# A change to a kernel

A Trainium2 kernel in raw Bass. Each change is traced through the code before it is run; then its result is given, and at the end why.

## The inputs

From the reference program:

~~~python
D_MODEL = 2048
BATCH = 1
SEQ = 128
DEPTH = 2
DEC_BATCH = 1
DEC_SEQ = 128
PAST_LEN = 128
GRID_W = 64
HEAD_DIM = 128
N_Q_HEADS = D_MODEL // HEAD_DIM
N_KV_HEADS = 4
Q_PER_KV = N_Q_HEADS // N_KV_HEADS
ATTN_WIDTH = N_Q_HEADS * HEAD_DIM
KV_WIDTH = N_KV_HEADS * HEAD_DIM
WINDOW = 128
BLOCK = 128
ROPE_BASE = 10000.0
SSD_WIDTH = 2 * D_MODEL
SSD_HEADDIM = 64
N_SSD_HEADS = SSD_WIDTH // SSD_HEADDIM
D_STATE = 128
N_SSD_GROUPS = 8
HEADS_PER_GROUP = N_SSD_HEADS // N_SSD_GROUPS
SSD_CHUNK = 128
D_CONV = 5
BC_WIDTH = N_SSD_GROUPS * D_STATE
CONV_WIDTH = SSD_WIDTH + 2 * BC_WIDTH
EPS = 1e-6
IN_SPLITS = (ATTN_WIDTH, KV_WIDTH, KV_WIDTH, ATTN_WIDTH, CONV_WIDTH, SSD_WIDTH, N_SSD_HEADS, N_SSD_HEADS, D_MODEL, D_MODEL)
IN_WIDTH = 19584
kernel_name = 'bidir_ssd_swa_hybrid_dit_step'
~~~

The reference program's inputs, by name, type and shape:

~~~text
x_prompt: float32 [1, 128, 2048]
x_sample: float32 [1, 128, 2048]
c: float32 [1, 2048]
cache_k: float32 [1, 2, 128, 4, 128]
cache_v: float32 [1, 2, 128, 4, 128]
state_ssm_fwd: float32 [1, 2, 64, 64, 128]
state_ssm_bwd: float32 [1, 2, 64, 64, 128]
c_ctx: float32 [2048]
norm_g: float32 [2, 2048]
w_mod: float32 [2, 2048, 6144]
b_mod: float32 [2, 6144]
w_in: float32 [2, 2048, 19584]
conv_w: float32 [2, 5, 6144]
conv_b: float32 [2, 6144]
attn_sink: float32 [2, 16]
a_log_fwd: float32 [2, 64]
a_log_bwd: float32 [2, 64]
dt_bias_fwd: float32 [2, 64]
dt_bias_bwd: float32 [2, 64]
d_skip: float32 [2, 64]
ssd_norm_g: float32 [2, 4096]
w_pa: float32 [2, 2048, 2048]
w_ps: float32 [2, 4096, 2048]
w_out: float32 [2, 2048, 2048]
final_norm_g: float32 [2048]
~~~

## The kernel

This version passes the check below. Parts that the changes do not touch are left out, as marked.

~~~python
from contextlib import ExitStack
import concourse.bass as bass
# ... lines 3 to 9 stand in the diff
P = 128
D_MODEL = 2048
DEPTH = 2
TOK = 128
HEAD_DIM = 128
# ... lines 15 to 17 left out
SSD_WIDTH = 2 * D_MODEL
HP = 64
NH = SSD_WIDTH // HP
NG = 8
HG = NH // NG
D_STATE = 128
# ... lines 24 to 29 stand in the diff
IN_SPLITS = (D_MODEL, KV_WIDTH, KV_WIDTH, D_MODEL, SSD_WIDTH + 2 * BC_WIDTH, SSD_WIDTH, 2 * NH, D_MODEL, D_MODEL)
C_Q, C_K, C_V, C_ZA, C_XBC, C_ZS, C_DT, C_GA, C_GS = [sum(IN_SPLITS[:i]) for i in range(9)]
C_BC = C_XBC + SSD_WIDTH
IN_WIDTH = sum(IN_SPLITS)
PH_DT = 0
# ... lines 35 to 44 left out
U_PS = U_SSD + NG
U_KV = U_PS + 4
U_Q = U_KV + 1
U_PA = U_Q + 4
U_OUT = U_PA + 4
# ... lines 50 to 56 stand in the diff
MOD_CHUNKS = tuple((layer, col) for layer, cols in ((0, (0, 2, 1, 3)), (0, (4, 5)), (1, (0, 2, 1, 3)), (1, (4, 5))) for col in cols)
FIRST_TILES = 4 * KT
def tiles_after():
    k = {}
    for layer in range(DEPTH):
# ... lines 62 to 79 left out
HOLDS = dict([(n, ("half", i)) for i, n in enumerate(LOAD_OF_HALF)] + [(n, ("tile", i)) for i, n in enumerate(LOAD_OF_TILE)])
# ... lines 81 to 83 left out
def constants():
    import numpy as np
    k = np.zeros((P, K_WIDTH), np.float32)
    t = np.arange(P)
    k[:, K_ID:K_ID + P] = np.eye(P)
    k[:, K_U:K_U + P] = t[:, None] <= t[None, :]
    k[:, K_L:K_L + P] = t[:, None] >= t[None, :]
    half = HEAD_DIM // 4
    freqs = (np.float32(10000.0) ** (-np.arange(half, dtype=np.float32) / np.float32(half))).astype(np.float32)
    for sec, pos in enumerate((t // 64, t % 64)):
        ang = pos.astype(np.float32)[:, None] * freqs[None, :]
        for hf, sign in enumerate((-1.0, 1.0)):
# ... lines 96 to 103 stand in the diff
    for j in range(4):
        for s in range(2):
            k[32 * j + s, K_MOD + 2 * j + s] = 1.0
    return k
class Chain:
    def __init__(self, eng, sem):
        self.eng, self.sem, self.n = eng, sem, 0
    def link(self, ins):
        ins.then_inc(self.sem, 1)
        self.n += 1
        return self.n
    def wait(self, n=None):
        self.eng.wait_ge(self.sem, self.n if n is None else n)
# ... lines 117 to 121 left out
def build(nc, a, o):
    with ExitStack() as ctx:
        def sb(name, shape, dt=F32):
            return ctx.enter_context(nc.sbuf_tensor(name, shape, dt))
# ... lines 126 to 129 left out
        hT_h = sb("hT_h", [P, KT, 256], F32R)
        hT_l = sb("hT_l", [P, KT, 256], F32R)
        Z = sb("Z", [P, 2, 32, 256], F32R)
# ... lines 133 to 135 left out
        raw = sb("raw", [P, SLOTS, 2 * N])
        w_h = sb("w_h", [P, 4, 2, N], F32R)
        w_l = sb("w_l", [P, 4, 2, N], F32R)
        X = sb("X", [P, 4096])
        x2 = X[:].rearrange("p (s n) -> p s n", s=2)
        xc = X[:, 0:1024]
# ... lines 142 to 155 stand in the diff
        yo = part(512)
        yo_b = part(512)
        stload = part(1024).rearrange("p (d t n) -> p d t n", d=2, t=4)
# ... lines 159 to 164 stand in the diff
        rows = part(512).rearrange("p (t n) -> p t n", t=4)
        sq_dump = part(2048)
        dtz, dte, dtu, dtd, dtv = [part(256) for _ in range(5)]
        arow, dtb = [part(2 * NH) for _ in range(2)]
        kT = part(1536, 0).rearrange("p (g b n) -> p g b n", g=4, b=3)
        vA = part(1536).rearrange("p (b n) -> p b n", b=3)
        qt = part(1024).rearrange("p (s n) -> p s n", s=2)
        qT = part(1024).rearrange("p (s h n) -> p s h n", s=2, h=4)
        Pc = part(512).rearrange("p (h n) -> p h n", h=4)
        Pl = part(1024).rearrange("p (h n) -> p h n", h=4)
        kraw = Pc.rearrange("p h n -> p (h n)")
# ... lines 176 to 195 stand in the diff
        modsb = sb("modsb", [P, 256])
        chw = sb("chw", [P, 320])
        sink = sb("sink", [P, N_Q])
        mcol = sb("mcol", [P, 2, 2, KT])
        SA = sb("SA", [P, NQ, NH])
        H = sb("H", [P, 2, 2, P], F32R)
        half_exp = sb("half_exp", [P, 2])
        ss = sb("ss", [P, 2])
        rstd = sb("rstd", [P, 2])
        sm = sb("sm", [P, 6, 8])
        PM = ctx.enter_context(nc.psum_tensor("PM", [P, 4, 512], F32))
        A = ctx.enter_context(nc.psum_tensor("A", [P, 4, 512], F32))
# ... lines 208 to 217 left out
        def s_(name):
            if name not in S:
                S[name] = sem(name)
            return S[name]
        me = [None]
        DMA = 16
# ... lines 224 to 237 left out
        def hi_half(act, c, i, n=N):
# ... lines 239 to 242 left out
            act.activation(w_h[:, k % RING, :, 0:n], half_raw(k, n), ACT.Copy).then_inc(hi_ready, 1)
        def lo_half(dve, c, i, n=N):
            k = 8 * c + i
            dve.wait_ge(hi_ready, k + 1)
            dve.tensor_tensor(w_l[:, k % RING, :, 0:n], half_raw(k, n),
                              w_h[:, k % RING, :, 0:n].bitcast(F32), ALU.subtract).then_inc(lo_ready, 1)
        def mm_half(pe, c, i, kind, par, hi=None, lo=None, last=7, n=N):
            pe.wait_ge(lo_ready, 8 * c + i + 1 + CR)
            mm = None
            for kk in range(2):
# ... lines 253 to 255 left out
                if kind == "tok":
                    for s in range(2):
# ... lines 258 to 260 left out
                        pe.matmul(out, hi[:, kt, tk], wh, start=bank_first, stop=False, skip_group_check=True)
                        pe.matmul(out, hi[:, kt, tk], wl, start=False, stop=False, skip_group_check=True)
                        mm = pe.matmul(out, lo[:, kt, tk], wh, start=False, stop=en, skip_group_check=True)
                elif kind == "ch":
                    for t in range(4):
                        out = PM[:, 2 * par + t // 2, (t % 2) * 256:(t % 2 + 1) * 256]
                        cs = slice(t * P, (t + 1) * P)
                        pe.matmul(out, wh[:, cs], hi[:, kt], start=st and t % 2 == 0, stop=False, skip_group_check=True)
                        pe.matmul(out, wh[:, cs], lo[:, kt], start=False, stop=False, skip_group_check=True)
                        mm = pe.matmul(out, wl[:, cs], hi[:, kt], start=False, stop=en, skip_group_check=True)
            mm.then_inc(w_used, 1)
        def mod_tile(pe, m):
# ... lines 273 to 277 left out
            for j in range(4):
                mm = pe.matmul(A[32 * j:32 * j + 32, 3, 0:256], cond[:, kt, :],
                               raw[:, n % SLOTS, j * 256:(j + 1) * 256], start=kt == 0, stop=kt == KT - 1, skip_group_check=True)
            mm.then_inc(mod_used, 1)
        def mod_evac(act, q):
            act.wait_ge(mod_used, KT * (q + 1))
            act.wait_ge(s_("modsb_read"), q)
            act.activation(modsb[:], A[:, 3, 0:256], ACT.Copy).then_inc(s_("mod_evac"), 1)
        def mod_cols(pe, q):
            pe.wait_ge(s_("mod_evac"), q + 1)
            pe.wait_ge(s_("modsb_read"), q)
            for c in range(2):
                mm = pe.matmul(A[:, 2, c * 8:(c + 1) * 8], modsb[:, c * P:(c + 1) * P], cst[:, K_MOD:K_MOD + 8],
                               start=c == 0, stop=True, skip_group_check=True)
            mm.then_inc(s_("mod_cols"), 1)
        def mod_scale(dve, q, cols_done):
# ... lines 294 to 296 left out
            dve.tensor_tensor(mcol[:, :, w, 8 * half:8 * half + 8].rearrange("p s (j c) -> p c j s", c=2),
                              A[:, 2, 0:16].rearrange("p (c j s) -> p c j s", c=2, s=2),
                              modcol[:, layer, w, 8 * half:8 * half + 8].rearrange("p (j c) -> p c j", c=2)
                              .unsqueeze(3).to_broadcast([P, 2, 4, 2]), ALU.add).then_inc(s_("modsb_read"), 1)
        def mod_gate(dve, q, half, layer):
            dve.wait_ge(s_("mod_evac"), q + 1)
            dve.wait_ge(s_("gbias_loaded"), (layer + 1) * 8 * DMA)
            dve.tensor_tensor(modg[:, half], modsb[:], gbias[:, half], ALU.add).then_inc(s_("modsb_read"), 1)
# ... lines 305 to 308 left out
        def wait_alone(eng, semaphore, value):
            eng.wait_ge(semaphore, value)
            eng.sem_inc(wait_passed, 1)
# ... lines 312 to 368 left out
        def _(pe):
# ... lines 370 to 378 left out
            def transpose(out, in_):
                return pe.transpose(out, in_, ident[0:in_.shape[0], 0:in_.shape[0]])
            def fp32(out, lhsT, rhs, start, stop=True):
                return pe.matmul(out, lhsT, rhs, start=start, stop=stop, skip_group_check=True)
            pe.wait_ge(s_("const_loaded"), DMA)
# ... lines 384 to 388 left out
            def layer(L, more):
# ... lines 390 to 418 left out
                for i in range(8):
                    if i % 2 == 0:
                        pe.wait_ge(s_("hT_ready"), L * 4 + i // 2 + 1)
                    mm_half(pe, base + PH_DT, i, "tok", 0, hT_h, hT_l, n=2 * NH)
# ... lines 423 to 426 left out
                def log_decays():
                    pe.wait_ge(s_("dA_ready"), L + 1)
                    fp32(A[:, 1, 0:256].rearrange("p (d s n) -> p d s n", d=2, s=2)[:, 0], Umat, SA[:, 8:10, :], True)
                    fp32(A[:, 1, 0:256].rearrange("p (d s n) -> p d s n", d=2, s=2)[:, 1], Lmat, SA[:, 10:12, :], False)
                    fp32(A[:, 1, 256:384].rearrange("p (d n) -> p d n", d=2), one.to_broadcast([P, P]),
                         SA[:, 8:12:2, :], False).then_inc(s_("acs_ready"), 1)
                    for ds in range(4):
                        for w in range(2):
                            mm = fp32(A[NH * w:NH * w + NH, 2, ds * P:(ds + 1) * P], SA[:, 8 + ds, :], (Umat, Lmat)[ds // 2], ds == 0)
                    mm.then_inc(s_("acsT_done"), 1)
                pe.wait_ge(s_("h32_ready"), L * 4 + 4)
                for j, st in enumerate(({}, {0: [log_decays]})):
# ... lines 439 to 441 left out
                def cb(q):
# ... lines 443 to 446 left out
                    if q >= 4:
                        pe.wait_ge(s_(("cb_even", "cb_odd")[q % 2]), L * 4 + (q - 4) // 2 + 1)
                    for s in range(2):
                        fp32(A[:, q % 4, s * P:(s + 1) * P], BC[:, q, s * P:(s + 1) * P], BC[:, NG + q, s * P:(s + 1) * P], s == 0)
                    fp32(A[:, q % 4, 256:384], BC[:, q, 0:P], ident, False).then_inc(s_("cb_done"), 1)
                def states_T(q):
                    if q == 0:
                        pe.wait_ge(s_("cb_even"), L * 4 + 4)
                        pe.wait_ge(s_("cb_odd"), L * 4 + 4)
# ... lines 456 to 462 left out
                def decay(q, h):
                    if h == 0:
                        pe.wait_ge(s_("H_ready"), L + 1)
                        pe.wait_ge(s_("ST_ready"), L * NG + q + 1)
# ... lines 467 to 479 stand in the diff
                    if q:
                        pe.wait_ge(s_("y_read"), L * NG + q)
                    for d in range(2):
                        mm = fp32(A[:, d, :], BC[:, NG + q, P:256], ST[:, d, :], True)
# ... lines 484 to 491 left out
                def y_diag(q, h):
# ... lines 493 to 495 left out
                    pe.wait_ge(s_("M_ready"), (L * NG + q) * HG + h + 1)
                    for s in range(2):
                        mm = fp32(A[:, s, h * HP:(h + 1) * HP], E[h % 4][:, 0, s, :], xt[:, s, h * HP:(h + 1) * HP], h == 0)
# ... lines 499 to 510 left out
                def final_states(q):
                    pe.wait_ge(s_("exp_done"), (L * NG + q) * HG + HG)
# ... lines 513 to 521 left out
                def ssd_steps(q):
# ... lines 523 to 525 left out
                    for h in range(HG):
# ... lines 527 to 551 left out
                def k_T():
# ... lines 553 to 556 left out
                    for b, src in enumerate((kraw, qt[:, 1], qt[:, 0])):
# ... lines 558 to 648 left out
        def _(act):
            me[0] = "act"
            ch = Chain(act, act_chain)
            F = ACT
            def halves(c, steps, first=0, n_halves=8, n=N):
                for i in range(n_halves):
                    hi_half(act, c, i, n)
                    for step in steps.get(first + i, ()):
# ... lines 657 to 664 stand in the diff
            act.activation(cond[:, :, 0:2].rearrange("p k s -> p s k"), A[:, 0, 96:128].rearrange("p (s k) -> p s k", s=2), F.Silu)\
                .then_inc(s_("cond_ready"), 1)
            act.activation(modcol[:].rearrange("p l w k -> p (l w k)"), A[:, 0, 0:96], F.Copy).then_inc(s_("modcol_ready"), 1)
            end_phase(act)
            def layer(L, more):
                base = L * CHUNKS
                def squares_x():
# ... lines 672 to 675 left out
                    for s in range(2):
                        if s:
                            ch.wait()
                        ch.link(act.activation(sq_dump, x2[:, s], F.Square, accum_out=ss[:, s:s + 1]))
                    ch.wait()
                    act.activation(sm[:, 0, 0:2], ss[:], F.Copy).then_inc(s_("ss_ready"), 1)
                    ch.reset()
                def params():
                    act.wait_ge(s_("rows_T"), L + 1)
                    act.activation(chw[:], A[:, 3, 0:320], F.Copy).then_inc(s_("chw_ready"), 1)
                    act.wait_ge(s_("small_loaded"), (L + 1) * 5 * DMA)
                    act.activation(arow, arow, F.Exp).then_inc(s_("arow_exp"), 1)
                def h_hi(q):
                    act.wait_ge(s_("h32_ready"), L * 4 + q + 1)
                    act.activation(hT_h[:, 4 * q:4 * q + 4].rearrange("p k n -> p (k n)"), h32[q % 2], F.Copy)\
# ... lines 691 to 704 left out
                    h_start()
                halves(base + PH_DT, {3: [] if L == 0 else [h_start], 6: [params]}, n=2 * NH)
                def dt_exp():
                    act.wait_ge(s_("dt_abs"), L + 1)
                    act.activation(dte, dtd, F.Exp, scale=-1.0).then_inc(s_("dt_exp"), 1)
# ... lines 710 to 715 stand in the diff
                    chunk_done(act, base + PH_BC + k)
                    act.wait_ge(s_("chw_ready"), L + 1)
                    act.wait_ge(s_("conv_silu"), L * 12 + k + ONE)
                    for t in range(4):
                        mm = act.activation(xc[:, t * 256:(t + 1) * 256].rearrange("p (s n) -> p s n", s=2),
                                            psum_sub(k % 2, t), F.Identity,
                                            bias=taps(5, 32 + 4 * k + t), scale=taps(2, 32 + 4 * k + t))
                    mm.then_inc(s_("conv_center"), 1)
                def bc_silu(k):
                    act.wait_ge(s_("conv_done"), L * 12 + k + 1 + ONE)
                    act.activation(BC[:, 4 * k:4 * k + 4, :].rearrange("p t n -> p (t n)"), xc, F.Silu)\
                        .then_inc(s_("conv_silu"), 1)
                def H_hi():
                    act.wait_ge(s_("acsT_done"), L + 1)
                    act.activation(H[:].rearrange("p d s n -> p (d s n)"), A[:, 2, :], F.Copy).then_inc(s_("H_hi"), 1)
                def decays():
# ... lines 732 to 738 stand in the diff
                    halves(base + PH_BC + j * 2, st)
                    halves(base + PH_BC + j * 2 + 1, st, first=8)
                def cb_odd(q):
                    act.wait_ge(s_("cb_done"), L * NG + q + 1)
                    act.activation(BC[:, q, :], A[:, q % 4, 0:256], F.Copy)
                    act.activation(Bt(q), A[:, q % 4, 256:384], F.Copy).then_inc(s_("cb_odd"), 1)
                def ST_copy(q):
                    act.wait_ge(s_("stT_done"), L * NG + q + 1)
                    act.activation(ST[:], A[:, 2:4, :], F.Copy).then_inc(s_("ST_ready"), 1)
# ... lines 748 to 751 left out
                    act.activation(zs[:], PM[:, 2:4, :], F.Silu).then_inc(bank_free[1], 1)
                def xt_evac(q):
                    act.wait_ge(s_("xt_T"), L * NG + q + 1)
                    if q:
                        act.wait_ge(s_("yD_ready"), L * NG + q)
# ... lines 757 to 762 stand in the diff
                    for d in range(2):
                        for s in range(2):
                            mm = act.activation(E[h % 4][:, d, s, :], A[:, 2 + h % 2, (2 * d + s) * P:(2 * d + s + 1) * P],
                                                F.Exp, bias=SA[:, 2 * d + s, q * HG + h:q * HG + h + 1])
                    mm.then_inc(s_("exp_done"), 1)
                def y_hi(q):
                    act.wait_ge(s_("yT_done"), L * NG + q + 1)
                    src = A[:, 0:2, :] if q == NG - 1 else PM[:, 2:4, :]
                    for t in range(4):
                        mm = act.activation(yT_h[:, q * 4 + t, :], src[:, t // 2, (t % 2) * 256:(t % 2 + 1) * 256], F.Copy,
                                            scale=chw[:, 288 + q * 4 + t:289 + q * 4 + t])
                    mm.then_inc(s_("y_hi"), 1)
                def stores(q):
                    act.wait_ge(s_("stf_done"), L * NG + q + 1)
                    act.activation(xw[:], A[:, 2:4, :], F.Copy).then_inc(s_("st_stored"), 1)
                def squares(q):
                    act.wait_ge(s_("yz_ready"), L * NG + q + 1)
                    for s in range(2):
                        if s:
                            ch.wait()
                        ch.link(act.activation(E[0].rearrange("p d s n -> p (d s n)"), y[:, s], F.Square, accum_out=ss[:, s:s + 1]))
                    ch.wait()
                    act.activation(sm[:, 0, 0:2], ss[:], F.Copy).then_inc(s_("yss_ready"), 1)
                def ssd_steps(q):
                    st = {0: [lambda: ST_copy(q)], 1: [lambda: z_silu(q)], 3: [lambda: xt_evac(q)], 13: [lambda: stores(q)]}
                    for h in range(HG):
# ... lines 789 to 792 left out
                def conv(g):
# ... lines 794 to 798 left out
                    for t in range(4):
                        mm = act.activation(xc[:, t * 256:(t + 1) * 256].rearrange("p (s n) -> p s n", s=2),
                                            psum_sub(0, t), F.Identity,
                                            bias=taps(5, 4 * g + t), scale=taps(2, 4 * g + t))
                    mm.then_inc(s_("conv_center"), 1)
                def silu(g):
                    act.wait_ge(s_("conv_done"), L * 12 + 4 + g + 1)
                    ins = act.activation(xc, xc, F.Silu)
                    ins.then_inc(s_("xc_ready"), 1)
                    act.wait_ge(s_("xc_ready"), L * NG + g + 1)
                    act.sem_inc(s_("conv_silu"), 1)
# ... lines 810 to 818 left out
                ssd_body(0, {3: [lambda: center(3)], 5: [lambda: bc_silu(3), lambda: end_phase(act)], 8: [lambda: cb_odd(1)], 10: [lambda: cb_odd(3)],
                             12: [lambda: cb_odd(5)], 14: [lambda: cb_odd(7)]})
# ... lines 821 to 823 left out
                def sigmoid(c, use):
                    chunk_done(act, c)
                    act.wait_ge(s_("sg_used"), L * 8 + use)
                    act.wait_ge(s_("y_part"), (L + 1) * NG * HG)
                    act.activation(sg[:], PM[:, 0:2, :], F.Sigmoid).then_inc(s_("sg_ready"), 1)
                    act.wait_ge(s_("sg_ready"), L * 8 + use + 1)
                    act.sem_inc(bank_free[0], 1)
# ... lines 831 to 846 left out
                def k_evac():
                    after_phase(act, L, 5)
                    chunk_done(act, base + PH_KV)
                    act.activation(qt[:, 0], PM[:, 0], F.Copy).then_inc(s_("kc_ready"), 1)
                def kT_evac():
                    act.wait_ge(s_("k_T"), L + 1)
                    act.activation(kT[:].rearrange("p g b n -> p b g n"),
                                   A[:, 0:3, :].rearrange("p b (g n) -> p b g n", g=4), F.Copy).then_inc(s_("kT_ready"), 1)
                    chunk_done(act, base + PH_KV + 1)
                    act.wait_ge(s_("kv_loaded"), (L + 1) * 2 * DMA)
                    act.activation(vA[:, 2], PM[:, 2], F.Copy)
                    act.activation(vA[:, 1], PM[:, 3], F.Copy).then_inc(bank_free[1], 1)
# ... lines 859 to 863 left out
                def q_evac(g):
                    chunk_done(act, base + PH_Q + g * 2)
                    act.wait_ge(s_("q_T"), L * 4 + g + ONE)
                    act.activation(qt[:, 0], PM[:, 0], F.Copy).then_inc(s_("qc_ready"), 1)
                def qT_evac(g):
                    act.wait_ge(s_("q_T"), L * 4 + g + 1 + ONE)
                    act.wait_ge(s_("scores_done"), L * 4 + g + ONE)
                    act.activation(qT[:].rearrange("p s h n -> p s (h n)"), A[:, 0:2, :], F.Copy).then_inc(s_("qT_ready"), 1)
                def soft(g):
# ... lines 873 to 877 left out
                    for h in range(4):
                        act.activation(Pl[:, h], A[:, h // 2, (h % 2) * 256:(h % 2 + 1) * 256], F.Exp,
                                       bias=sm[:, 1, 4 + h:5 + h], scale=SCALE, accum_out=sm[:, 2, 4 + h:5 + h])
                    act.activation(sm[:, 4], sm[:, 3], F.Exp).then_inc(s_("exps_done"), 1)
                def attn_steps(q):
                    G = L * 4 + q
                    def pT_evac():
                        act.wait_ge(s_("p_T"), G + 1 + ONE)
                        act.activation(PT[:], A[:, 0:3, :], F.Copy).then_inc(s_("PT_ready"), 1)
# ... lines 887 to 889 left out
                    def a_hi():
                        act.wait_ge(s_("a_read"), G + 1 + ONE)
                        act.activation(aT_h[:, span(q * 4, 4), :],
                                       zaT.rearrange("p (k n) -> p k n", k=4), F.Copy).then_inc(s_("a_hi"), 1)
# ... lines 894 to 903 left out
                def m_hi(q):
                    act.wait_ge(s_("m_T"), L * 4 + q + 1 + ONE)
                    act.activation(mT_h[:, span(q * 4, 4), :],
                                   m_banks(q).rearrange("p b (k n) -> p (b k) n", k=2), F.Copy).then_inc(s_("m_hi"), 1)
# ... lines 908 to 937 left out
            for s in range(2):
                if s:
                    ch.wait()
                ch.link(act.activation(arena[:, 2048:4096], x2[:, s], F.Square, accum_out=ss[:, s:s + 1]))
            ch.wait()
            act.activation(sm[:, 0, 0:2], ss[:], F.Copy).then_inc(s_("ss_ready"), 1)
        @block.vector
        def _(dve):
# ... lines 946 to 952 left out
            def tt(out, a_, b_, op):
                return dve.tensor_tensor(out, a_, b_, op)
            dve.sem_inc(bank_free[0], 1)
            dve.sem_inc(bank_free[1], 1)
# ... lines 957 to 959 left out
            def rope(src, out):
# ... lines 961 to 972 left out
                ch.wait()
                return tt(out, out, rtmp, ALU.add)
            tap_done = {}
            def conv_taps(par, tile, which=(0, 1, 3, 4)):
# ... lines 977 to 980 left out
                for j in which:
                    d = j - 2
                    lo_, hi_ = max(0, -d), TOK - max(0, d)
                    for t, (acc, u) in enumerate(at):
                        if j > 0:
                            ch.wait(tap_done[t])
                        o_ = acc[:, :, lo_:hi_]
                        ins = dve.scalar_tensor_tensor(out=o_, in0=u[:, :, lo_ + d:hi_ + d], scalar=taps(j, tile + t),
                                                       in1=o_, op0=ALU.mult, op1=ALU.add)
                        if not (j == 4 and t == 3):
                            tap_done[t] = ch.link(ins)
                if which[-1] == 4:
                    ins.then_inc(bank_free[par], 1)
            def layer(L, more):
                base, ub = L * CHUNKS, L * USES
                def norm_x():
                    after_phase(dve, L, 0)
                    dve.wait_ge(s_("rstd_ready"), L + 1)
                    for s in range(2):
                        ins = dve.tensor_scalar(x2[:, s], x2[:, s], rstd[:, s:s + 1], None, ALU.mult)
                    ins.then_inc(s_("xn_ready"), 1)
                def params():
                    dve.wait_ge(s_("arow_exp"), L + 1)
                    dve.tensor_scalar(arow, arow, -1.0, None, ALU.mult).then_inc(s_("arow_ready"), 1)
                def mod_gamma(q, layer_of):
                    hs = slice(8 * (MOD_CHUNKS[q][1] % 2), 8 * (MOD_CHUNKS[q][1] % 2) + 8)
                    dve.wait_ge(s_("modsb_read"), q + 1)
                    ch.link(dve.scalar_tensor_tensor(out=mcol[:, :, 1, hs], in0=mcol[:, :, 1, hs], scalar=1.0,
                                                     in1=modcol[:, layer_of, 2, hs].unsqueeze(1).to_broadcast([P, 2, 8]),
                                                     op0=ALU.add, op1=ALU.mult))
                    ch.wait()
                def h(q):
# ... lines 1013 to 1015 left out
                    for t in range(4):
                        for s in range(2):
                            at = t * 256 + s * P
                            kt = 4 * q + t
                            ins = dve.tensor_scalar(h32[q % 2][:, at:at + P],
                                                    PM[:, 2 * (q % 2) + t // 2, at % 512:at % 512 + P],
                                                    mcol[:, s, 1, kt:kt + 1], mcol[:, s, 0, kt:kt + 1], ALU.mult, ALU.add)
                    ins.then_inc(s_("h32_ready"), 1)
                    dve.wait_ge(s_("hT_hi"), L * 4 + q + 1)
                    hs = hT_h[:, 4 * q:4 * q + 4].rearrange("p k n -> p (k n)")
                    tt(hT_l[:, 4 * q:4 * q + 4].rearrange("p k n -> p (k n)"), h32[q % 2], hs.bitcast(F32), ALU.subtract)\
# ... lines 1027 to 1044 left out
                halves(base + PH_DT, {3: [] if L == 0 else [h_start], 7: [params]}, n=2 * NH)
                def dt_abs():
                    chunk_done(dve, base + PH_DT)
                    z4 = dtz.rearrange("p (s n) -> p s n", s=2)
                    ch.link(tt(z4, A[:, 0, 0:256].rearrange("p (s n) -> p s n", s=2),
                               dtb.unsqueeze(1).to_broadcast([P, 2, 2 * NH]), ALU.add))
                    ch.wait()
                    dve.scalar_tensor_tensor(out=dtd, in0=dtz, scalar=-1.0, in1=dtz, op0=ALU.mult, op1=ALU.max).then_inc(s_("dt_abs"), 1)
                def dt_u():
                    dve.wait_ge(s_("dt_exp"), L + 1)
                    dve.tensor_scalar(dtu, dte, 1.0, None, ALU.add).then_inc(s_("dt_u"), 1)
                def dt_end():
                    dve.wait_ge(s_("dt_u"), L + 1)
                    ch.link(dve.tensor_scalar(dtd, dtu, -1.0, None, ALU.add))
                    ch.wait()
                    ch.link(tt(dte, dte, dtd, ALU.subtract))
                    dve.wait_ge(s_("dt_ln"), L + 1)
                    ch.link(dve.reciprocal(dtu, dtu))
                    ch.wait()
                    ch.link(tt(dte, dte, dtu, ALU.mult))
                    ch.link(dve.scalar_tensor_tensor(out=dtz, in0=dtz, scalar=0.0, in1=dtv, op0=ALU.max, op1=ALU.add))
                    ch.wait()
                    dt_v = SA[:, 4:8, :].rearrange("p (d s) n -> p s d n", d=2)
# ... lines 1068 to 1073 stand in the diff
                    ins.then_inc(s_("dA_ready"), 1)
                    end_phase(dve)
                    end_phase(dve)
                def conv_bc(k):
                    dve.wait_ge(s_("conv_center"), L * 12 + k + 1)
                    conv_taps(k % 2, 32 + 4 * k)
                    dve.wait_ge(bank_free[k % 2], ub + U_BC + k // 2 + 2)
                    dve.sem_inc(s_("conv_done"), 1)
                def cumulative():
                    dve.wait_ge(s_("acs_ready"), L + 1)
                    ch.link(dve.tensor_scalar(SA[:, 0:4, :].rearrange("p q n -> p (q n)"), A[:, 1, 0:256], -1.0, None, ALU.mult))
                    ch.wait()
                    tt(SA[:, 12:14, :], A[:, 1, 256:384].rearrange("p (d n) -> p d n", d=2), SA[:, 0:4:2, :], ALU.add)\
                        .then_inc(s_("tail_ready"), 1)
                def H_lo():
                    dve.wait_ge(s_("H_hi"), L + 1)
                    Hl = H[64:128].rearrange("p d s n -> p (d s n)")
                    tt(Hl, A[64:128, 2, :], Hl.bitcast(F32), ALU.subtract).then_inc(s_("H_ready"), 1)
# ... lines 1092 to 1097 stand in the diff
                    halves(base + PH_BC + j * 2, st)
                    halves(base + PH_BC + j * 2 + 1, st, first=8)
                ch.reset()
                def cb_even(q):
# ... lines 1102 to 1119 stand in the diff
                    for d, to in enumerate((yo, yo_b)):
                        ins = tt(to.rearrange(hv, h=HG), A[:, d, :].rearrange(hv, h=HG),
                                 SA[:, 14 + d, q * HG:(q + 1) * HG].unsqueeze(2).to_broadcast([P, HG, HP]), ALU.mult)
                    ins.then_inc(s_("yoff_read"), 1)
                    dve.wait_ge(s_("yoff_read"), L * NG + q + 1)
                    ch.link(tt(yo, yo, yo_b, ALU.add))
                def add_y(q):
                    G = L * NG + q
                    dve.wait_ge(s_("yD_ready"), G + 1)
                    dve.wait_ge(s_("y_part"), G * HG + HG)
                    tt(y[:], y[:], A[:, 0:2, :], ALU.add).then_inc(s_("y_read"), 1)
                    dve.wait_ge(s_("y_read"), G + 1)
                    ch.link(tt(y[:, 1], y[:, 1], yo, ALU.add))
                    ch.wait()
                    dve.wait_ge(bank_free[1], ub + U_SSD + q + 2)
                    tt(y[:], y[:], zs[:], ALU.mult).then_inc(s_("yz_ready"), 1)
                def scale_y(q):
                    dve.wait_ge(s_("yrstd_ready"), L * NG + q + 1)
                    for s in range(2):
                        ins = dve.tensor_scalar(y[:, s], y[:, s], rstd[:, s:s + 1], None, ALU.mult)
                    ins.then_inc(s_("yn_ready"), 1)
                def y_lo(q):
                    dve.wait_ge(s_("y_hi"), L * NG + q + 1)
                    src = A[:, 0:2, :] if q == NG - 1 else PM[:, 2:4, :]
                    for t in range(4):
                        ins = dve.scalar_tensor_tensor(out=yT_l[:, q * 4 + t, :], in0=src[:, t // 2, (t % 2) * 256:(t % 2 + 1) * 256],
                                                       scalar=chw[:, 288 + q * 4 + t:289 + q * 4 + t],
                                                       in1=yT_h[:, q * 4 + t, :].bitcast(F32), op0=ALU.mult, op1=ALU.subtract)
                    ins.then_inc(s_("yT_read"), 1)
                def ssd_steps(q):
                    st = {3: [lambda: y_off(q)], 14: [lambda: add_y(q)]}
                    if q:
                        st[1] = [lambda: scale_y(q - 1)]
# ... lines 1153 to 1158 stand in the diff
                    conv_taps(0, 4 * g, (0, 1))
                def conv_2(g):
                    conv_taps(0, 4 * g, (3, 4))
                    dve.wait_ge(bank_free[0], ub + U_SSD + g + 2)
                    dve.sem_inc(s_("conv_done"), 1)
# ... lines 1164 to 1170 left out
                ssd_body(0, {4: [lambda: conv_bc(3)], 5: [lambda: end_phase(dve)], 7: [lambda: cb_even(0)], 9: [lambda: cb_even(2)],
                             11: [lambda: cb_even(4)], 13: [lambda: cb_even(6)]})
# ... lines 1173 to 1175 left out
                def gate_s(q):
# ... lines 1177 to 1180 left out
                    ins = tt(x2[:, :, cs], PM[:, 2:4, :], sg[:], ALU.mult)
                    ins.then_inc(s_("sg_used"), 1)
                    dve.wait_ge(s_("sg_used"), L * 8 + q + 1 + ONE)
                    dve.sem_inc(bank_free[1], 1)
# ... lines 1185 to 1200 left out
                def k_rope():
# ... lines 1202 to 1206 left out
                    dve.sem_inc(bank_free[0], 1)
# ... lines 1208 to 1213 left out
                def q_rope(g):
# ... lines 1215 to 1221 left out
                    dve.sem_inc(bank_free[0], 1)
                def maxima(g):
# ... lines 1224 to 1226 left out
                    ch.link(dve.tensor_reduce(sm[:, 0, 4:8], A[:, 0:2, :].rearrange("p b (h n) -> p (b h) n", h=2), AX_X, ALU.max))
                    ch.wait()
                    sk = sink[:, span(g * 4, 4)]
                    sk = sk.unsqueeze(1).to_broadcast([P, 2, 4])
                    v = lambda r: sm[:, r].rearrange("p (s h) -> p s h", s=2)
                    ch.link(dve.scalar_tensor_tensor(out=v(1), in0=v(0), scalar=SCALE, in1=sk, op0=ALU.mult, op1=ALU.max))
                    ch.wait()
                    ch.link(dve.tensor_scalar(sm[:, 1], sm[:, 1], -1.0, None, ALU.mult))
                    ch.wait()
                    tt(v(3), v(1), sk, ALU.add).then_inc(s_("nm_ready"), 1)
                def normalize(g):
                    G = L * 4 + g
                    dve.wait_ge(s_("exps_done"), G + 1)
                    ch.link(tt(sm[:, 5], sm[:, 2], sm[:, 4], ALU.add))
                    ch.wait()
                    ch.link(dve.reciprocal(sm[:, 5], sm[:, 5]))
                    ch.wait()
                    tt(Pc[:], Pc[:], sm[:, 5, 0:4].unsqueeze(2).to_broadcast([P, 4, P]), ALU.mult)
                    tt(Pl[:], Pl[:], sm[:, 5, 4:8].unsqueeze(2).to_broadcast([P, 4, 256]), ALU.mult).then_inc(s_("p_ready"), 1)
                def attn_steps(q):
                    G = L * 4 + q
                    def a_mul():
# ... lines 1249 to 1251 left out
                        for s in range(2):
                            ins = tt(zv[:, :, s], A[:, 3 - s, :].rearrange("p (h n) -> p h n", h=4), zv[:, :, s], ALU.mult)
                        ins.then_inc(s_("a_read"), 1)
                        dve.wait_ge(s_("a_hi"), G + 1)
                        sl = span(q * 4, 4)
                        tt(aT_l[:, sl, :], zaT.rearrange("p (k n) -> p k n", k=4), aT_h[:, sl, :].bitcast(F32), ALU.subtract)\
# ... lines 1258 to 1269 left out
                def merge(q):
# ... lines 1271 to 1274 left out
                    tt(m32[:], PM[:, 2:4, :], sg[:], ALU.mult).then_inc(s_("sg_used"), 1)
                    dve.wait_ge(s_("sg_used"), L * 8 + q + 4 + 1 + ONE)
                    dve.sem_inc(bank_free[1], 1)
                    cs = span(q * N, N)
                    tt(m32[:], m32[:], x2[:, :, cs], ALU.add).then_inc(s_("m_ready"), 1)
                def m_lo(q):
                    dve.wait_ge(s_("m_hi"), L * 4 + q + 1)
                    sl = span(q * 4, 4)
                    tt(mT_l[:, sl, :], m_banks(q).rearrange("p b (k n) -> p (b k) n", k=2), mT_h[:, sl, :].bitcast(F32),
                       ALU.subtract).then_inc(s_("mT_ready"), 1)
# ... lines 1285 to 1295 left out
                def resid(j, par):
# ... lines 1297 to 1300 left out
                    tt(gb[par][:], PM[:, 2 * par:2 * par + 2, :], gb[par][:], ALU.mult).then_inc(bank_free[par], 1)
                    dve.wait_ge(bank_free[par], ub + U_OUT + j + 2)
                    tt(x2[:, :, span(j * (2 * N) + par * N, N)], gb[par][:], xch[par][:], ALU.add).then_inc(s_("xnew"), 1)
# ... lines 1304 to 1324 left out
            for s in range(2):
                ins = dve.scalar_tensor_tensor(out=x2[:, s], in0=x2[:, s], scalar=rstd[:, s:s + 1], in1=fng,
                                               op0=ALU.mult, op1=ALU.mult)
            ins.then_inc(s_("y_final"), 1)
        @block.gpsimd
# ... lines 1330 to 1337 stand in the diff
                pool.dma_start(rows[48 * L:48 * L + 32, 3], a["b_mod"][L, 0:2 * D_MODEL].rearrange("(k p) -> k p", p=P))\
                    .then_inc(s_("mod_rows_loaded"), DMA)
                pool.dma_start(rows[48 * L + 32:48 * L + 48, 3], a["norm_g"][L].rearrange("(k p) -> k p", p=P))\
                    .then_inc(s_("mod_rows_loaded"), DMA)
            for s, v in enumerate((a["x_prompt"][0], a["x_sample"][0])):
# ... lines 1343 to 1348 left out
            def rms(count, width, ready, done):
                wait_alone(pool, s_(ready), count)
                ch.link(pool.tensor_scalar(rstd[:], sm[:, 0, 0:2], 1.0 / width, EPS, ALU.mult, ALU.add))
                ch.wait()
                pool.tensor_tensor(rstd[:], rstd[:], half_exp[:], ALU.pow).then_inc(s_(done), 1)
            def layer(L, more):
# ... lines 1355 to 1361 left out
                def bcast(v, n):
                    return v.unsqueeze(0).to_broadcast([P, n])
                for d, (al, db) in enumerate((("a_log_fwd", "dt_bias_fwd"), ("a_log_bwd", "dt_bias_bwd"))):
                    pool.dma_start(arow[:, d * NH:(d + 1) * NH], bcast(a[al][L], NH)).then_inc(s_("small_loaded"), DMA)
                    pool.dma_start(dtb[:, d * NH:(d + 1) * NH], bcast(a[db][L], NH)).then_inc(s_("small_loaded"), DMA)
                pool.dma_start(SA[:, 16, :], bcast(a["d_skip"][L], NH)).then_inc(s_("small_loaded"), DMA)
# ... lines 1368 to 1374 left out
                def load_states(q):
                    for d, st in enumerate(("state_ssm_fwd", "state_ssm_bwd")):
                        src = a[st][0, L, span(q * HG, HG)].rearrange("h r n -> (h r) n").rearrange("(t p) n -> p t n", p=P)
                        pool.dma_start(stload[:, d], src).then_inc(s_("st_loaded"), DMA)
                def ssd_group(q):
# ... lines 1380 to 1384 left out
                    for d in range(2):
                        ins = pool.tensor_tensor(xw[:, d].rearrange(hv, h=HG), xt[:, 0].rearrange(hv, h=HG),
                                                 SA[:, 12 + d, q * HG:(q + 1) * HG].unsqueeze(2).to_broadcast([P, HG, HP]), ALU.mult)
                    ins.then_inc(s_("xw_ready"), 1)
                    if q:
                        wait_alone(pool, s_("yT_done"), G)
                    for s in range(2):
                        ins = pool.tensor_tensor(y[:, s].rearrange(hv, h=HG), xt[:, s].rearrange(hv, h=HG),
                                                 SA[:, 16, q * HG:(q + 1) * HG].unsqueeze(2).to_broadcast([P, HG, HP]), ALU.mult)
                    ins.then_inc(s_("yD_ready"), 1)
                    if q < NG - 1:
                        wait_alone(pool, s_("y_part"), G * HG + HG)
                        load_states(q + 1)
                    wait_alone(pool, s_("st_stored"), G + 1)
                    for d, st in enumerate(("state_f_out", "state_b_out")):
                        dst = o[st][0, L, span(q * HG, HG)].rearrange("h r n -> (h r) n").rearrange("(t p) n -> p t n", p=P)
# ... lines 1401 to 1409 left out
                for half in range(2):
                    for j in range(4):
                        col = 2 * D_MODEL + half * MOD_N + j * 256
                        pool.dma_start(gbias[32 * j:32 * j + 2, half], a["b_mod"][L, col:col + 256].unsqueeze(0).to_broadcast([2, 256]))\
# ... lines 1414 to 1438 left out
                def gate_and_x(j, par):
                    for s in range(2):
                        gate = gate_dram[s, span(j * (2 * N) + par * N, N)]
                        pool.dma_start(gb[par][:, s], gate.unsqueeze(0).to_broadcast([P, N])).then_inc(s_(f"gb_loaded{par}"), DMA)
# ... lines 1443 to 1458 left out
            pool.dma_start(fng, a["final_norm_g"].unsqueeze(0).to_broadcast([P, D_MODEL])).then_inc(s_("fng_loaded"), DMA)
# ... lines 1460 to 1485 left out
~~~

## The check

Each version is built for the chip and then run in the instruction-level simulator with its race detector on. The run must end, and the outputs must be finite and agree with the reference within bounds. A version can fail by a data race, a semaphore race, a deadlock, NaN or inf, wrong values, a read of memory that it has not written, or a refusal by the build. The simulator fills memory that was never written with NaN and refuses most reads of bytes that still belong to an earlier tile.

## Change 1, to the kernel above

~~~diff
--- before.py
+++ after.py
@@ -3,7 +3,6 @@
 from concourse import mybir
 F32 = mybir.dt.float32
 F32R = mybir.dt.float32r
-BF16 = mybir.dt.bfloat16
 ACT = mybir.ActivationFunctionType
 ALU = mybir.AluOpType
 AX_X = mybir.AxisListType.X
@@ -24,6 +23,8 @@
 BC_WIDTH = NG * D_STATE
 D_CONV = 5
 EPS = 1e-6
+DT_LEAST = 1.2e-38
+FINITE = 3.0e38
 SCALE = HEAD_DIM ** -0.5
 N = 512
 KT = D_MODEL // P
@@ -50,7 +51,7 @@
 USES = U_OUT + 2
 PHASES = 9
 NQ = 17
-K_ID, K_U, K_L, K_COS, K_SIN, K_MOD, K_NEG, K_SEL, K_WIDTH = 0, 128, 256, 384, 512, 640, 648, 904, 968
+K_ID, K_U, K_L, K_COS, K_SIN, K_MOD, K_SEL, K_WIDTH = 0, 128, 256, 384, 512, 640, 648, 712
 SLOTS = 5
 RING = 4
 MOD_N = 1024
@@ -96,8 +97,6 @@
             at = sec * 64 + hf * 32
             k[:, K_COS + at:K_COS + at + 32] = np.cos(ang)
             k[:, K_SIN + at:K_SIN + at + 32] = sign * np.sin(ang)
-    k[:, K_NEG:K_NEG + P] = np.where(t[:, None] > t[None, :], -1e30, 0.0)
-    k[:, K_NEG + P:K_NEG + 2 * P] = np.where(t[:, None] < t[None, :], -1e30, 0.0)
     for h in range(NH):
         k[h, K_SEL + h] = 1.0
         k[NH + h, K_SEL + h] = 1.0
@@ -142,14 +141,15 @@
         xt = X[:, 1024:2048].rearrange("p (s n) -> p s n", s=2)
         y = X[:, 2048:3072].rearrange("p (s n) -> p s n", s=2)
         zs = X[:, 3072:4096].rearrange("p (s n) -> p s n", s=2)
-        arena = sb("arena", [P, 9216])
+        arena = sb("arena", [P, 9472])
         used_to = [0]
         def part(n, at=None):
             at = used_to[0] if at is None else at
             used_to[0] = at + n
-            assert used_to[0] <= 9216
+            assert used_to[0] <= 9472
             return arena[:, at:at + n]
-        BC = part(4096, 0).rearrange("p (t n) -> p t n", n=256)
+        BCX = part(4352, 0).rearrange("p (t n) -> p t n", n=256)
+        BC = BCX[:, 1:17]
         E = [part(512).rearrange("p (d s n) -> p d s n", d=2, s=2) for _ in range(2)]
         xw = part(1024).rearrange("p (d n) -> p d n", d=2)
         ST = part(1024).rearrange("p (d n) -> p d n", d=2)
@@ -159,6 +159,8 @@
         E += [stload[:, i].rearrange("p t n -> p (t n)").rearrange("p (d s n) -> p d s n", d=2, s=2) for i in range(2)]
         def CB(q):
             return BC[:, q, :].rearrange("p (s n) -> p s n", s=2)
+        def CBm(q):
+            return BCX[:, q:q + 2, :].rearrange("p d (s n) -> p d s n", s=2)
         def Bt(q):
             return BC[:, NG + q, 0:P]
         h32 = [part(1024, 0), part(1024)]
@@ -176,20 +178,17 @@
         PT = part(1536).rearrange("p (b n) -> p b n", b=3)
         rtmp = PT[:, 0]
         zaT = part(1024)
-        sg = part(1024, 8192).rearrange("p (s n) -> p s n", s=2)
+        sg = part(1024, 8448).rearrange("p (s n) -> p s n", s=2)
         m32 = part(1024, 0).rearrange("p (s n) -> p s n", s=2)
         gb = [part(1024, 1024 + 1024 * i).rearrange("p (s n) -> p s n", s=2) for i in range(2)]
         xch = [part(1024, 3072 + 1024 * i).rearrange("p (s n) -> p s n", s=2) for i in range(2)]
         fng = part(2048, 0)
-        neg32 = part(256, 0)
-        sel32 = part(NH)
+        sel32 = part(NH, 0)
         modg = part(512, 0).rearrange("p (t n) -> p t n", t=2)
         gbias = part(512).rearrange("p (t n) -> p t n", t=2)
-        cst = sb("cst", [P, K_NEG])
+        cst = sb("cst", [P, K_SEL])
         ident, Umat, Lmat = cst[:, K_ID:K_ID + P], cst[:, K_U:K_U + P], cst[:, K_L:K_L + P]
         one = cst[0:P, K_U + P - 1:K_U + P]
-        neg = sb("neg", [P, 2, P], BF16)
-        identb = sb("identb", [P, P], BF16)
         sel = sb("sel", [P, NH], F32R)
         cond = sb("cond", [P, KT, 32])
         modcol = sb("modcol", [P, DEPTH, 3, KT])
@@ -467,13 +466,8 @@
                     if h >= 2:
                         pe.wait_ge(s_("exp_done"), (L * NG + q) * HG + h - 1)
                     b = A[:, 2 + h % 2, :]
-                    pe.matmul(b, sel[:, q * HG + h:q * HG + h + 1].to_broadcast([P, P]), H[:].rearrange("p d s n -> p (d s n)"),
-                              start=True, stop=False, skip_group_check=True)
-                    mm = None
-                    for d in range(2):
-                        mm = pe.matmul(b[:, d * 256:(d + 1) * 256].rearrange("p (s n) -> p s n", s=2), identb[:],
-                                       neg[:, d:d + 1, :].to_broadcast([P, 2, P]), start=False, stop=True,
-                                       skip_group_check=True)
+                    mm = pe.matmul(b, sel[:, q * HG + h:q * HG + h + 1].to_broadcast([P, P]), H[:].rearrange("p d s n -> p (d s n)"),
+                                   start=True, stop=True, skip_group_check=True)
                     mm.then_inc(s_("decay_done"), 1)
                 def y_start(q):
                     pe.wait_ge(s_("ST_ready"), L * NG + q + 1)
@@ -657,8 +651,6 @@
                         step()
             act.wait_ge(s_("const_loaded"), DMA)
             act.wait_ge(s_("masks_loaded"), DMA)
-            act.activation(neg[:], neg32.rearrange("p (d n) -> p d n", d=2), F.Copy)
-            act.activation(identb[:], ident, F.Copy)
             act.activation(sel[:], sel32, F.Copy).then_inc(s_("const_cast"), 1)
             act.wait_ge(s_("mod_rows_T"), 1)
             act.wait_ge(s_("cond_zero"), 1)
@@ -710,6 +702,9 @@
                 def dt_ln():
                     act.wait_ge(s_("dt_u"), L + 1)
                     act.activation(dtv, dtu, F.Ln).then_inc(s_("dt_ln"), 1)
+                def dt_log():
+                    act.wait_ge(s_("dt_least"), L + 1)
+                    act.activation(dtv, dtu, F.Ln).then_inc(s_("dt_log"), 1)
                     end_phase(act)
                     end_phase(act)
                 def center(k):
@@ -732,7 +727,7 @@
                     act.wait_ge(s_("tail_ready"), L + 1)
                     act.activation(SA[:, 14:16, :], SA[:, 1:4:2, :], F.Exp, scale=-1.0)
                     act.activation(SA[:, 12:14, :], SA[:, 12:14, :], F.Exp).then_inc(s_("ew_exp"), 1)
-                for j, st in enumerate(({4: [dt_exp], 5: [dt_ln]},
+                for j, st in enumerate(({4: [dt_exp], 5: [dt_ln], 7: [dt_log]},
                                         {2: [H_hi], 3: [lambda: center(1)], 5: [lambda: bc_silu(1)], 6: [decays]})):
                     st[11] = [lambda: center(2 * j)]
                     st[13] = [lambda: bc_silu(2 * j)]
@@ -757,6 +752,8 @@
                     act.activation(xt[:], PM[:, 2:4, :], F.Copy).then_inc(s_("xt_ready"), 1)
                 def exp(q, h):
                     G = L * NG + q
+                    if h == 0:
+                        act.wait_ge(s_("bias_ready"), L + 1)
                     act.wait_ge(s_("decay_done"), G * HG + h + 1)
                     if h >= 4:
                         act.wait_ge(s_("y_part"), G * HG + h - 3)
@@ -1068,6 +1065,7 @@
                     ch.link(tt(dt_v, dte.rearrange("p (s d n) -> p s d n", s=2, d=2),
                                dtz.rearrange("p (s d n) -> p s d n", s=2, d=2), ALU.add))
                     ch.wait()
+                    dve.tensor_scalar(dtu, SA[:, 4:8, :].rearrange("p q n -> p (q n)"), DT_LEAST, None, ALU.max).then_inc(s_("dt_least"), 1)
                     for d in range(2):
                         ins = tt(SA[:, 8 + 2 * d:10 + 2 * d, :], SA[:, 4 + 2 * d:6 + 2 * d, :],
                                  arow[:, d * NH:(d + 1) * NH].unsqueeze(1).to_broadcast([P, 2, NH]), ALU.mult)
@@ -1092,6 +1090,10 @@
                 def decay_dt():
                     dve.wait_ge(s_("ew_exp"), L + 1)
                     ch.link(tt(SA[:, 12:14, :], SA[:, 12:14, :], SA[:, 4:8:2, :], ALU.mult))
+                    dve.wait_ge(s_("dt_log"), L + 1)
+                    ch.link(tt(SA[:, 0:4, :], SA[:, 0:4, :], dtv.rearrange("p (q n) -> p q n", q=4), ALU.add))
+                    ch.wait()
+                    dve.sem_inc(s_("bias_ready"), 1)
                 for j, st in enumerate(({4: [dt_abs], 5: [dt_u], 6: [dt_end]},
                                         {3: [H_lo], 4: [lambda: conv_bc(1)], 5: [cumulative], 8: [decay_dt]})):
                     st[12] = [lambda: conv_bc(2 * j)]
@@ -1102,18 +1104,21 @@
                     dve.wait_ge(s_("cb_done"), L * NG + q + 1)
                     dve.tensor_copy(BC[:, q, :], A[:, q % 4, 0:256])
                     dve.tensor_copy(Bt(q), A[:, q % 4, 256:384]).then_inc(s_("cb_even"), 1)
+                def masked(q):
+                    if q == 0:
+                        dve.wait_ge(s_("cb_even"), L * 4 + 4)
+                        dve.wait_ge(s_("cb_odd"), L * 4 + 4)
+                    for d, mask in enumerate((Umat, Lmat)):
+                        ins = tt(CBm(q)[:, d], CB(q), mask.unsqueeze(1).to_broadcast([P, 2, P]), ALU.mult)
+                    ch.link(ins)
                 def M(q, h):
                     dve.wait_ge(s_("exp_done"), (L * NG + q) * HG + h + 1)
                     if h == 0:
-                        dve.wait_ge(s_("cb_even"), L * 4 + 4)
-                        dve.wait_ge(s_("cb_odd"), L * 4 + 4)
+                        ch.wait()
                     e = E[h % 4]
-                    ev = e.rearrange("p d s n -> p (d s) n")
-                    ch.link(tt(ev, ev, SA[:, 4:8, q * HG + h].unsqueeze(2).to_broadcast([P, 4, P]), ALU.mult))
-                    ch.wait()
-                    ch.link(tt(e[:, 0], e[:, 0], e[:, 1], ALU.add))
-                    ch.wait()
-                    tt(e[:, 0], e[:, 0], CB(q), ALU.mult).then_inc(s_("M_ready"), 1)
+                    ch.link(dve.scalar_tensor_tensor(out=e, in0=e, scalar=FINITE, in1=CBm(q), op0=ALU.min, op1=ALU.mult))
+                    ch.wait()
+                    tt(e[:, 0], e[:, 0], e[:, 1], ALU.add).then_inc(s_("M_ready"), 1)
                 def y_off(q):
                     dve.wait_ge(s_("yoff_done"), L * NG + q + 1)
                     hv = "p (h n) -> p h n"
@@ -1153,6 +1158,7 @@
                         st[6] = [lambda: y_lo(q - 1)]
                     for h in range(HG):
                         st[3 + h] = [lambda h=h: M(q, h)] + st.get(3 + h, [])
+                    st[2] = [lambda: masked(q)]
                     return st
                 def conv_1(g):
                     dve.wait_ge(s_("conv_center"), L * 12 + 4 + g + 1)
@@ -1330,8 +1336,8 @@
         def _(pool):
             me[0] = "pool"
             ch = Chain(pool, pool_chain)
-            pool.dma_start(cst[:], a["cst"][:, 0:K_NEG]).then_inc(s_("const_loaded"), DMA)
-            pool.dma_start(arena[:, 0:2 * P + NH], a["cst"][:, K_NEG:K_WIDTH]).then_inc(s_("masks_loaded"), DMA)
+            pool.dma_start(cst[:], a["cst"][:, 0:K_SEL]).then_inc(s_("const_loaded"), DMA)
+            pool.dma_start(sel32, a["cst"][:, K_SEL:K_WIDTH]).then_inc(s_("masks_loaded"), DMA)
             for s, v in enumerate((a["c_ctx"], a["c"][0])):
                 pool.dma_start(rows[96 + 16 * s:112 + 16 * s, 3], v.rearrange("(k p) -> k p", p=P)).then_inc(s_("mod_rows_loaded"), DMA)
             for L in range(DEPTH):
~~~

### Trace

1. The hunks in order.
- `BF16` goes. `DT_LEAST` and `FINITE` are added. `K_NEG` and its two masks go; `K_SEL` is 648, `K_WIDTH` 712.
- `arena` grows 9216 to 9472 words. `BCX` has 17 tiles of 256, `BC = BCX[:, 1:17]`, and later `part`s move up 256.
- `CBm(q)` is `BCX[:, q:q+2]`, shape [P,2,2,128].
- `sg` moves to 8448, `sel32` to word 0. `neg32`, `neg`, `identb` go.
- PE `decay`: one matmul into `A[:, 2 + h % 2]`, no mask matmuls.
- ACT: two casts go. New `dt_log` waits `dt_least`, writes `dtv`, takes over both `end_phase(act)`, and runs at step 7. `exp` waits `bias_ready` at h == 0.
- DVE: `dt_end` writes `dtu` and increments `dt_least`. `decay_dt` adds `dtv` into `SA[:, 0:4]` and increments `bias_ready`. New `masked(q)` at step 2; `M` is rewritten.
- Pool: `cst` and `sel32` loads use `K_SEL`.

2. Constants and space. `cst` was 648 wide and stays 648; `sel32` gets columns 648..712, 64 = NH words. `sg` ends at 8448 + 1024 = 9472, equal to the assert. The arena gains 1024 bytes while `neg` (512) and `identb` (256) leave, a net 256 bytes. The removed casts carried no wait or increment; `const_cast` stays on the `sel` copy. `decay_done` still rides on a matmul, with `start=True` clearing its own bank.

3. Are `dtu` and `dtv` safe in the dt phase? The new write of `dtu` follows `ch.wait()`, which covers the linked reciprocal and `dte * dtu`. ACT's read of `dtu` in `dt_ln` is closed by `dve.wait_ge(s_("dt_ln"), L + 1)`. `dt_log` overwrites `dtv` after `dt_least`, which comes after the linked read of `dtv` was waited for. Layout: `dt_v` views `SA[:, 4:8]` as (d s), so `dtu` and `dtv` are in order q = 2d+s, the order of the bias `SA[:, 2 * d + s, ...]`. The indices agree.

4. Does moving `end_phase(act)` to step 7 deadlock? `dt_log` needs `dt_least` from DVE step 6 (`dt_end`), which needs `dt_ln` from ACT step 5. No cycle appears among the printed lines. The bodies of `end_phase` and `after_phase` are left out.

5. Is `dtv` overwritten before the late read in `decay_dt`? Offsets after the shift: `BCX` 0..4352, `E` to 5376, `xw` to 6400, `ST` to 7424, `yo` to 7936, `yo_b` to 8448, `stload` 8448..9472, matching the limit. Then `h32` 0..2048, `rows` to 2560, `sq_dump` to 4608, and `dtz`, `dte`, `dtu`, `dtd`, `dtv` at 4608, 4864, 5120, 5376, 5632. So `dtv` is 5632..5888, inside `xw` (5376..6400). Pool writes `xw` in `ssd_group(0)`; its opening waits are left out. `stores` also writes `xw`, much later, behind `stf_done`. `bc_silu(k)` writes only up to 4352, below `dtv`. `decay_dt` runs on DVE before `conv_bc(2)` and `conv_bc(3)`, and `end_phase(dve)` at step 5 of `ssd_body(0)` follows it. Nothing printed puts a writer on `dtv` early.

6. Who reads `SA[:, 0:4]` before it is rewritten? `decays` on ACT reads `SA[:, 1:4:2]`, then a second activation increments `ew_exp`. The Trainium skill, PSUM — Partial Sum Buffer, states that ScalarE's queue is strict FIFO and that an increment attached to an engine instruction fires at its completion; `decay_dt` waits `ew_exp` ≥ L+1 first. DVE's own read of `SA[:, 0:4:2]` in `cumulative` carries `tail_ready`, which ACT waits for before `ew_exp`. The new add is linked, waited, and only then is `bias_ready` raised by `sem_inc`, so `exp(q, 0)` reads a finished bias. One increment per layer meets L+1.

7. `masked(q)` by hand. `CB(q)` is `BCX[q+1]`.
- q=0: d=0 writes `BCX[0]` (the spare tile) from `BCX[1]`·U; d=1 writes `BCX[1]` in place with L.
- q=3: writes `BCX[3]` from `BCX[4]`, then `BCX[4]` in place.
- q=7: writes `BCX[7]`, then `BCX[8]`. `Bt` and C live in `BCX[9..16]` and are untouched.
The source was written by `cb_even` and `cb_odd`, waited at L·4+4 for q=0. PE's reads of `BC[:, q]` in `cb(q)` precede those through `cb_done`.

8. Two same-engine write-after-read pairs arise. In `masked(q)`, d=0 reads `BCX[q+1]` and d=1 writes it with no wait between. Also d=0 of group q writes `BCX[q]`, which `M(q-1, 7)` read. The second is closed: that read is linked and followed by `ch.wait()` inside `M`. The first has no semaphore. The Trainium skill, VectorE: DVE Perf Modes, warns that a same-engine read-after-write is unsafe without a semaphore; here no instruction reads what its neighbour wrote. The later instruction streams behind the earlier on one in-order queue, reading each element of `BCX[q+1]` before it writes it. How the race detector treats this write-after-read is not stated, so a residual risk stays.

9. Is the read of `CBm(q)` in `M(q, 0)` ordered? Only the d=1 instruction is linked, and `M` calls `ch.wait()` at h == 0. The d=0 write precedes it on the same FIFO queue, with that linked instruction between writer and reader. `st[2]` was empty on DVE (keys 1, 3..10, 14), so the assignment drops nothing in `ssd_steps`. The extra dict of `ssd_body(0)` has no key 2 either.

10. Does the unmasked exponent yield inf? For d=0, `H` holds the cumulative sums acs[t] along columns and the bias is −acs[p] + ln dt[p]. On the masked side, p > t, the argument acs[t] − acs[p] is positive, up to the sum of 127 terms dt·exp(a_log). It passes about 88.7 only if those terms average 0.7; the input draws are left out. If it overflows, `E` holds +inf for one instruction, then `min` with 3.0e38 gives a finite value and the mask entry 0·CB gives 0. On the kept side the argument is at most ln dt, so the product is ordinary. No inf·0 forms. An inf would exist only in the intermediate `E`, if at all.

11. Values. Before: (e0·dt0·[p≤t] + e1·dt1·[p≥t])·CB. Now exp(arg + ln dt)·U·CB + exp(...)·L·CB. `Umat` is p ≤ t and `Lmat` p ≥ t, matching the old −1e30 regions, with the diagonal kept in both. The added error is that of `Ln` on dt, absolute in the exponent and small. `DT_LEAST` 1.2e-38 is a normal fp32, so the log stays finite near −87.

12. Operand legality. `scalar_tensor_tensor` gets `e` and `CBm(q)` as [P,2,2,128] views, both contiguous 512 words in SBUF from partition 0, with an immediate scalar. The broadcast mask is [P,2,128] with a zero step, the form `dtb` uses in `dt_abs`. A three-dimension limit on this instruction would matter only if contiguous dims were not merged; the Trainium skill does not say.

13. Weighing. No printed line yields a fault certain on every schedule. Possible ones, in order of meeting: a build refusal of the 4-D operands, an early `xw` write over `dtv`, the write-after-read in `masked`, a transient inf in `E`. The riskiest new access is `M` reading `CBm(q)`, closed by `ch.link(ins)` and the `ch.wait()` at h == 0. The version is expected to pass.

Verdict before the run: it passes the check (chance of passing: 57 in 100).

### Result

The version produced NaN or inf.

~~~text
NonfiniteError: dt.float32@A_set+1664:[[2048, 128], [1, 128]]_acted has 1035 nonfinite elements, 6.317138671875%
~~~

## Trying a fix

Step 10 names this fault but takes the inf in `E` as harmless. The check stops at the exponential: offset 1664 is 3·512 + 128, so `A[:, 3, 128:256]`, odd h, d=0, s=1; 1035 of 128·128 values overflow. The cap must precede `F.Exp`; the later `min` with `FINITE` cannot help.

~~~diff
--- before.py
+++ after.py
@@ -760,6 +760,12 @@
                     for d in range(2):
                         for s in range(2):
-                            mm = act.activation(E[h % 4][:, d, s, :], A[:, 2 + h % 2, (2 * d + s) * P:(2 * d + s + 1) * P],
-                                                F.Exp, bias=SA[:, 2 * d + s, q * HG + h:q * HG + h + 1])
+                            ins = act.activation(E[h % 4][:, d, s, :], A[:, 2 + h % 2, (2 * d + s) * P:(2 * d + s + 1) * P],
+                                                 F.Relu, bias=SA[:, 2 * d + s, q * HG + h:q * HG + h + 1], scale=-1.0)
+                    ch.link(ins)
+                    ch.wait()
+                    for d in range(2):
+                        for s in range(2):
+                            mm = act.activation(E[h % 4][:, d, s, :], E[h % 4][:, d, s, :], F.Exp,
+                                                bias=SA[:, 8 + 2 * d + s, q * HG + h:q * HG + h + 1], scale=-1.0)
                     mm.then_inc(s_("exp_done"), 1)
                 def y_hi(q):
@@ -1092,5 +1098,7 @@
                     ch.link(tt(SA[:, 12:14, :], SA[:, 12:14, :], SA[:, 4:8:2, :], ALU.mult))
                     dve.wait_ge(s_("dt_log"), L + 1)
-                    ch.link(tt(SA[:, 0:4, :], SA[:, 0:4, :], dtv.rearrange("p (q n) -> p q n", q=4), ALU.add))
+                    ch.link(dve.tensor_scalar(SA[:, 0:4, :].rearrange("p q n -> p (q n)"),
+                                              SA[:, 0:4, :].rearrange("p q n -> p (q n)"), -1.0, None, ALU.mult))
+                    ch.link(dve.tensor_copy(SA[:, 8:12, :].rearrange("p q n -> p (q n)"), dtv))
                     ch.wait()
                     dve.sem_inc(s_("bias_ready"), 1)
~~~

With `SA[:, 0:4]` negated to acs, `Relu` gives max(acs[p] - acs[t], 0), so the exponent never exceeds ln dt. Kept entries stay the same, and masked ones become dt times 0. The log of dt sits in `SA[:, 8:12]`, whose printed readers finished before `H_lo`. No new wait crosses engines. Risks are a left-out reader of those rows, the count of the ACT chain, and a second fault in `masked` that the overflow hid. Chance of passing: 77 in 100.

The patched version passed the check.

The run confirms that keeping the exponent at or below ln dt clears the nonfinite result, and shows no race over `SA[:, 8:12]` or in `masked`; it was not run on a chip. The patch cures the fault. It adds four activations and one `ch.wait()` on ACT per head, and leaves the `min` with `FINITE` without an inf to catch.

## Why change 1 failed

The deciding rule comes from the message: the run stops at the activation's own nonfinite result, so a clamp in a later instruction comes too late. Before the change, the `neg` matmuls in `decay` added −1e30 on the masked side ahead of `F.Exp`. By the code, a +inf would be cut to 3.0e38 and multiplied by 0·CB, so likely only the checker objects; that was not run on a chip.

The trace in hindsight. Step 10 reached the place and closed it wrongly: "If it overflows, `E` holds +inf for one instruction, then `min` with 3.0e38 gives a finite value". The check lists NaN or inf as a failure, and the message shows that this holds for an intermediate result too. The step also left the overflow open because "the input draws are left out". The printed diff pointed to it: `FINITE = 3.0e38` with `ALU.min` has no purpose unless `E` overflows, and the removed −1e30 masks were the only bound on the masked side's argument ahead of `F.Exp`. The threshold of 0.7 per term (88.7/127) is right for the sum alone; it leaves out ln dt[p], which step 10 itself puts in the bias. Step 13 looked for a fault "certain on every schedule", though this overflow depends on the inputs and not on the schedule.

Its other suspicions did not come true. The patched version keeps the 4-D operands, `masked` and the late read of `dtv` in `decay_dt`, and it passed with no build refusal and no race reported.

To carry over. When a change moves a mask from before an `Exp` activation to after it, bound the argument on the masked side: a later `min` against a large constant signals that inf is expected, and the check stops at the activation that produces it.
